# Hybrid transformer layer with three token mixers and routed expert MLP

A Trainium2 kernel in Tile, and a series of changes to it. Each change is traced through the code, then its result is given.

`hybrid` layer-normalises 1024 tokens plus 16 meta tokens, projects them with matmuls over split fp16 operands (`xh`, `xl`, `w_h`, `w_l`), and feeds a gated delta-rule mixer and two attention mixers. The delta-rule loop walks `ORDER`, the meta block and then eight blocks of 128 rows with two chunks each; its PSUM tiles come from `bank`, with three `pp` slots, one `tr` slot and four `ga` slots. In these parts Tile derives the waits between engines from the accesses to each tile. A router then picks four experts per token, and `moe_experts` runs them with semaphores of its own through `take` and `give`. A final `layer_norm` over `accd` writes the output.

## The inputs

The reference program's inputs, by name, type and shape:

~~~text
x: float32 [1, 1024, 1024]
meta_tokens: float32 [16, 1024]
ln_in_g: float32 [1024]
ln_in_b: float32 [1024]
w_in: float32 [1, 1024, 3340]
diff_lambda: float32 [1, 4, 64]
diff_subln_g: float32 [1, 128]
fox_forget_b: float32 [1, 4]
gdn_conv_w: float32 [1, 4, 768]
gdn_a_log: float32 [1, 4]
gdn_dt_bias: float32 [1, 4]
gdn_norm_g: float32 [1, 64]
w_out: float32 [1, 1024, 1024]
ln1_g: float32 [1, 1024]
ln1_b: float32 [1, 1024]
router_w: float32 [1, 1024, 32]
router_b: float32 [1, 32]
expert_w1: float32 [1, 32, 1024, 2048]
expert_b1: float32 [1, 32, 2048]
expert_w2: float32 [1, 32, 1024, 1024]
expert_b2: float32 [1, 32, 1024]
ln2_g: float32 [1, 1024]
ln2_b: float32 [1, 1024]
~~~

## The kernel

This version passes the check below. Parts that the changes do not touch are left out, as marked.

~~~python
import math
from contextlib import ExitStack
import concourse.bass as bass
import concourse.tile as tile
from concourse import mybir
from concourse._compat import with_exitstack
FT = mybir.dt.float32
F16 = mybir.dt.float16
BF = mybir.dt.bfloat16
I32 = mybir.dt.int32
U32 = mybir.dt.uint32
AF = mybir.ActivationFunctionType
OP = mybir.AluOpType
AX = mybir.AxisListType
ds = bass.ds
PSUM = bass.MemoryType.PSUM
DRAM = bass.MemoryType.DRAM
T, D, NM, NT = 1024, 1024, 16, 8
NK = T + NM
NE = 32
ALPHA = 2.0 ** 0.25
MASK = -1e30
LAM0 = 0.2
C_DQ, C_DK, C_DV, C_FQ, C_FK, C_FV, C_FF, C_G, C_GB, C_GZ = 0, 512, 1024, 1536, 1792, 2048, 2304, 2308, 3076, 3084
SX, SW, SQ, SM = 2.0 ** 7, 2.0 ** 8, 2.0 ** 5, 2.0 ** 4
SH = 2.0 ** 10
S1S, S2S = SX * SW, SH * SW
SMW = SM * SW
SS = SQ * SQ
SA = 1.702
NMAX = 512
NPOS = 64
NATIVE = [64, 96]
SPLIT = [128, 192, 256, 320, 384, 448, 512]
CLS = [None] + [(n, 0) for n in NATIVE] + [(n, 1) for n in SPLIT]
NCLS = len(CLS)
def moe_experts(tc, pool, psum, w1, w2, x1d, accd, slot, b1t, item, nitv, ident):
    nc = tc.nc
    NR = 12
    raw = [pool.tile([128, 2048], FT, name=f"raw{i}") for i in range(NR)]
    wh = [pool.tile([128, 2048], F16, name=f"wh{i}") for i in range(4)]
    wl = [pool.tile([128, 2048], F16, name=f"wl{i}") for i in range(4)]
    xs = pool.tile([128, 8, 2, NMAX], F16, name="xs")
    xn = pool.tile([128, 8, 96], FT, name="xn")
    hs = pool.tile([128, 8, 2, NMAX], F16, name="hs")
    hn = pool.tile([128, 8, 96], FT, name="hn")
    xrow = [pool.tile([128, D], FT, name=f"xrow{i}") for i in range(3)]
    ybuf = [pool.tile([128, 512], FT, name=f"ybuf{i}") for i in range(3)]
    gb = [pool.tile([128, NMAX], FT, name=f"gb{i}") for i in range(3)]
    lb = [pool.tile([128, NMAX], FT, name=f"lb{i}") for i in range(3)]
    yT = pool.tile([128, 4, 96], FT, name="yT")
    idxG = pool.tile([128, 4], I32, name="idxG")
    idxS = pool.tile([128, 8], I32, name="idxS")
    bD = pool.tile([128, 16], FT, name="bD")
    bDs = pool.tile([128, 8], FT, name="bDs")
    bA = pool.tile([128, 16], FT, name="bA")
    gD = pool.tile([128, 4], FT, name="gD")
    gDs = pool.tile([128, 4], FT, name="gDs")
    pg = [psum.tile([128, 512], FT, name=f"pg{i}") for i in range(2)]
    pl = [psum.tile([128, 512], FT, name=f"pl{i}") for i in range(2)]
    px = [psum.tile([128, 4, 128], FT, name=f"px{i}") for i in range(2)]
    py = [psum.tile([128, 512], FT, name=f"py{i}") for i in range(2)]
    sem = {}
    def S(name):
        if name not in sem:
            sem[name] = tc.alloc_semaphore(name)
        return sem[name]
    PE, ACT, DVE, POOL, SP = nc.tensor, nc.scalar, nc.vector, nc.gpsimd, nc.sync
    def take(eng, name, n=1):
        eng.wait_ge(S(name), n).then_inc(S(name), -n)
    def give(eng, name, n=1):
        eng.sem_inc(S(name), n)
    def seq(eng, inst):
        name = "self" + str(eng.engine)
        inst.then_inc(S(name), 1)
        take(eng, name)
    gate = slot.bitcast(FT)
    def row(eng, it, f, hi):
        return eng.value_load(item[0:1, ds(it * 4 + f, 1)], min_val=0, max_val=hi)
    def wview(t, kind):
        return t.rearrange("p (k g c) -> p k g c", k=4, g=2)
    def nblk(n):
        return (n + 127) // 128
# ... lines 84 to 162 left out
    def act_T(k):
# ... lines 164 to 168 left out
        for b in range(nblk(n)):
            r = min(128, n - b * 128)
            for kh in range(2):
# ... lines 172 to 174 left out
                ACT.activation(xs[:, kh * 4:kh * 4 + 4, 0, b * 128:b * 128 + r], px[kh][:, :, :r], AF.Copy,
                               scale=SX).then_inc(S("xhready"), 1)
        act_unit(0)
        act_unit(1)
    def act_unit(u):
        take(ACT, f"fullS{u}", 32 if u < 8 else 16)
        ACT.activation(wh[u % 4], raw[u], AF.Copy, scale=SW).then_inc(S("whready"), 1)
    def act_hcopy(n, j):
        take(ACT, "aready")
        ACT.activation(hs[:, j, 0, :n], lb[j % 3][:, :n], AF.Copy, scale=SH / SA).then_inc(S("hready"), 1)
    def act_S1(k):
        n, kind = CLS[k]
        if kind:
            act_unit(2)
        for j in range(8):
            c, jj = divmod(j, 2)
            take(ACT, "plfull")
            ACT.activation(lb[j % 3][:, :n], pl[j % 2][:, :n], AF.Identity, scale=1.0 / S1S if kind else 1.0,
                           bias=bA[:, 8 + j:9 + j]).then_inc(S("plfree"), 1)
            if not kind and jj == 1:
                give(ACT, f"free{2 * c}")
# ... lines 196 to 200 left out
            ACT.activation(gb[j % 3][:, :n], gb[j % 3][:, :n], AF.Silu,
                           scale=SA / S1S if kind else SA).then_inc(S("siready"), 1)
            if kind and j:
                act_hcopy(n, j - 1)
# ... lines 205 to 208 left out
    def act_S2(k, h):
        n, kind = CLS[k]
        if not kind:
            take(ACT, "yTfull")
            give(ACT, f"free{8 + 2 * h}")
            give(ACT, f"free{9 + 2 * h}")
            ACT.activation(yT[:, :, :n], py[0][:, :4 * n].rearrange("p (d n) -> p d n", d=4), AF.Copy,
                           scale=1.0 / SA).then_inc(S("yTready"), 1)
    def dve_T(k):
        if CLS[k] is None:
# ... lines 219 to 237 left out
    def dve_unit(u):
        take(DVE, "whready")
        DVE.scalar_tensor_tensor(wl[u % 4], raw[u], SW, wh[u % 4], op0=OP.mult,
                                 op1=OP.subtract).then_inc(S("wlfull"), 1)
        DVE.engine_nop().then_inc(S(f"free{u}"), 1)
    def dve_hlo(n, j):
        take(DVE, "hready")
        DVE.scalar_tensor_tensor(hs[:, j, 1, :n], lb[j % 3][:, :n], SH / SA, hs[:, j, 0, :n], op0=OP.mult,
                                 op1=OP.subtract).then_inc(S("hsfull"), 1)
    def dve_S1(k):
# ... lines 248 to 250 left out
        for j in range(8):
            g, l = gb[j % 3][:, :n], lb[j % 3][:, :n]
            take(DVE, "pgfull")
            DVE.tensor_scalar(g, pg[j % 2][:, :n], (bDs if kind else bD)[:, j:j + 1], 7.0 * (S1S if kind else 1.0),
                              op0=OP.add, op1=OP.min).then_inc(S("gready"), 1)
            if kind and j < 7:
                dve_unit(j + 3)
# ... lines 258 to 269 left out
    def dve_S2(k, h):
        n, kind = CLS[k]
        for b in range(nblk(n)):
            r = min(128, n - b * 128)
            bank = b % 2 if kind else 1
            v = (h * nblk(n) + b) % 3
            take(DVE, "pyfull")
            take(DVE, f"yfree{v}")
            DVE.tensor_scalar(ybuf[v][:r, :], py[bank][:r, :], (gDs if kind else gD)[:r, b:b + 1], None,
                              op0=OP.mult).then_inc(S(f"yfull{v}"), 1)
            DVE.engine_nop().then_inc(S(f"pyfree{bank}"), 1)
    def pool_gather(k):
        if CLS[k] is None:
# ... lines 283 to 294 left out
    def settle(b):
        POOL.wait_ge(S(f"gdma{b}"), 16)
        POOL.inc_swdge_sem([S(f"gdma{b}")], [16], mode="sub")
        give(POOL, f"xfull{b}")
# ... lines 299 to 340 left out
        def nit(eng):
            return eng.value_load(nitv[0:1, 0:1], min_val=1, max_val=NPOS)
# ... lines 343 to 428 left out
def hybrid(ctx, tc, a, out, dbg=None):
    nc = tc.nc
    PE, ACT, V, G, SP = nc.tensor, nc.scalar, nc.vector, nc.gpsimd, nc.sync
    dbg = dbg or {}
    dram = ctx.enter_context(tc.tile_pool(name="dram", bufs=1, space=DRAM))
    x0d = dram.tile([T, D], FT, name="x0d")
    x1d = dram.tile([T + 128, D], FT, name="x1d")
    accd = dram.tile([T + 128, D], FT, name="accd")
    slotd = dram.tile([128 * 256, 2], I32, name="slotd")
    kp = ctx.enter_context(tc.tile_pool(name="kp", bufs=1, side="left"))
    ident = kp.tile([128, 128], FT, name="ident")
    slot = kp.tile([128, 256, 2], I32, name="slot")
    b1t = kp.tile([128, 512], FT, name="b1t")
    item = kp.tile([1, 4 * (NPOS + 1)], I32, name="item")
    nitv = kp.tile([1, 1], I32, name="nitv")
    mhalf = kp.tile([128, 8], FT, name="mhalf")
    front = ctx.enter_context(ExitStack())
    cp = front.enter_context(tc.tile_pool(name="consts", bufs=1, side="left"))
    def const(shape, name, dt=FT):
        return cp.tile(shape, dt, name=name)
    def bcast(ap, n, p=128):
        return bass.AP(tensor=ap.tensor, offset=ap.offset, ap=[[0, p], [1, n]])
    identb = const([128, 128], "identb", BF)
    triu = const([128, 128], "triu")
    triub = const([128, 128], "triub", BF)
    onesb = const([128, 128], "onesb", BF)
# ... lines 455 to 463 left out
    gsub = const([128, 128], "gsub")
    gnorm = const([128, 64], "gnorm")
    nlam = const([128, 1], "nlam")
    sm4 = const([128, 3, 4], "sm4")
    nega = const([128, 4], "nega")
    cw = const([128, 6, 4], "cw")
    V.memset(mhalf, -0.5)
    with tc.tile_pool(name="ctmp", bufs=1, side="left", reuse_waits="tile") as tp:
        io = tp.tile([128, 128], I32, name="io")
        G.iota(io, pattern=[[1, 128]], base=0, channel_multiplier=-1)
# ... lines 474 to 487 left out
        ior = tp.tile([128, 64], I32, name="ior")
        ioc = tp.tile([128, 64], I32, name="ioc")
# ... lines 490 to 492 left out
        rowf = tp.tile([128, 64], FT, name="rowf")
        colf = tp.tile([128, 64], FT, name="colf")
        V.tensor_copy(rowf, ior)
        V.tensor_copy(colf, ioc)
        gtm = tp.tile([128, 64], FT, name="gtm")
        V.tensor_tensor(gtm, rowf, colf, op=OP.is_gt)
        V.tensor_scalar(mchunk, gtm, MASK, None, op0=OP.mult)
        lt = tp.tile([128, 3, 64], I32, name="lt")
        lf = tp.tile([128, 4, 64], FT, name="lf")
# ... lines 502 to 508 left out
        ios = tp.tile([4, 4, 64], I32, name="ios")
        G.iota(ios, pattern=[[1, 4], [0, 64]], base=0, channel_multiplier=-1)
        V.tensor_scalar(selh, ios, 0.0, None, op0=OP.is_equal)
        iob = tp.tile([128, 4, 128], I32, name="iob")
        G.iota(iob, pattern=[[1, 4], [0, 128]], base=0, channel_multiplier=-1)
        selt = tp.tile([128, 3, 4, 128], FT, name="selt")
# ... lines 515 to 518 left out
        lamv = tp.tile([128, 4, 64], FT, name="lamv")
        SP.dma_start(lamv.rearrange("p a b -> p (a b)"), bcast(a["diff_lambda"], 256))
        lprod = tp.tile([128, 2, 64], FT, name="lprod")
        lv = lamv.rearrange("p (a b) c -> p a b c", b=2)
        V.tensor_mul(lprod, lv[:, :, 0, :], lv[:, :, 1, :])
        lsum = tp.tile([128, 4], FT, name="lsum")
        V.tensor_reduce(lsum[:, 0:2], lprod, axis=AX.X, op=OP.add)
        ACT.activation(lsum[:, 0:2], lsum[:, 0:2], AF.Exp)
        V.tensor_sub(lsum[:, 2:3], lsum[:, 0:1], lsum[:, 1:2])
        V.tensor_scalar(nlam, lsum[:, 2:3], LAM0, -1.0, op0=OP.add, op1=OP.mult)
        SP.dma_start(gsub, bcast(a["diff_subln_g"], 128))
        V.tensor_scalar(gsub, gsub, 1.0 - LAM0, None, op0=OP.mult)
        SP.dma_start(gnorm, bcast(a["gdn_norm_g"], 64))
        for i, nm in enumerate(("fox_forget_b", "gdn_a_log", "gdn_dt_bias")):
            SP.dma_start(sm4[:, i, :], bcast(a[nm], 4))
        ACT.activation(nega, sm4[:, 1, :], AF.Exp)
        V.tensor_scalar(nega, nega, -1.0, None, op0=OP.mult)
        zero = tp.tile([128, D], FT, name="zero")
# ... lines 537 to 540 left out
        G.iota(slot[:, :, 0], pattern=[[0, 256]], base=T, channel_multiplier=1)
        SP.dma_start(slotd.rearrange("(p c) f -> p (c f)", p=128), slot.rearrange("p c f -> p (c f)"))
    def rsqrt(o, i, scale, e):
        G.tensor_scalar(o, i, scale, e, op0=OP.mult, op1=OP.add)
        G.tensor_tensor(o, o, mhalf[:o.shape[0], 0:o.shape[1]], op=OP.pow)
    def layer_norm(pool, o, x, p, e, g, b, eng):
        st = pool.tile([128, 2, 6], FT, name="lnst", bufs=3)
        mv = pool.tile([128, 4], FT, name="lnmv", bufs=3)
        for h in range(2):
            V.bn_stats(st[:p, h, :], x[:p, h * 512:(h + 1) * 512])
        V.bn_aggr(mv[:p, 0:2], st[:p].rearrange("p a b -> p (a b)"))
        rsqrt(mv[:p, 2:3], mv[:p, 1:2], 1.0, e)
        V.tensor_scalar(mv[:p, 3:4], mv[:p, 0:1], mv[:p, 2:3], -1.0, op0=OP.mult, op1=OP.mult)
        ACT.activation(o[:p], x[:p], AF.Identity, scale=mv[:p, 2:3], bias=mv[:p, 3:4])
        eng.tensor_mul(o[:p], o[:p], g[:p])
        eng.tensor_add(o[:p], o[:p], b[:p])
    keep = front.enter_context(tc.tile_pool(name="keep", bufs=1, side="left", reuse_waits="tile"))
    dqs = [keep.tile([128, 4, NK], F16, name=f"dqs{i}") for i in range(2)]
    dks = [keep.tile([128, 4, NK], F16, name=f"dks{i}") for i in range(2)]
    fqs = [keep.tile([128, 2, NK], F16, name=f"fqs{i}") for i in range(2)]
    fks = [keep.tile([128, 2, NK], F16, name=f"fks{i}") for i in range(2)]
    zg = keep.tile([128, NT, 256], FT, name="zg")
    cumb = keep.tile([128, NK], BF, name="cumb")
    gts = keep.tile([128, 9, 12], FT, name="gts")
    proj = ExitStack()
    ps = proj.enter_context(tc.tile_pool(name="ps", bufs=1, space=PSUM))
    xp = proj.enter_context(tc.tile_pool(name="xp", bufs=1, side="right"))
    xh = xp.tile([128, 8, NK], F16, name="xh")
    xl = xp.tile([128, 8, NK], F16, name="xl")
    wp = proj.enter_context(tc.tile_pool(name="wp", bufs=2, side="right"))
    gdn = ExitStack()
    def bank(tag):
        return ps.tile([128, 512], FT, name=tag, tag=tag, bufs={"pp": 3, "tr": 1, "ga": 4}[tag])
    ROWS = [128] * NT + [NM]
    ORDER = [8] + list(range(NT))
    def load_w(c0, n):
        wr = wp.tile([128, 8, 132], FT, name="wr")
        SP.dma_start(wr[:, :, :n], a["w_in"][0, :, c0:c0 + n].rearrange("(k p) c -> p k c", p=128))
        w_h = wp.tile([128, 8, 132], F16, name="w_h")
        w_l = wp.tile([128, 8, 132], F16, name="w_l")
        ACT.activation(w_h[:, :, :n], wr[:, :, :n], AF.Copy, scale=SW)
        V.scalar_tensor_tensor(w_l[:, :, :n], wr[:, :, :n], SW, w_h[:, :, :n], op0=OP.mult, op1=OP.subtract)
        return w_h, w_l
    SEG = ((0, 352), (352, 352), (704, 336))
    def proj_cm(c0, use):
        w_h, w_l = load_w(c0, 128)
        for s0, n in SEG:
            pp = bank("pp")
            for k in range(8):
                PE.matmul(pp[:, :n], w_h[:, k, :128], xh[:, k, s0:s0 + n], start=k == 0, stop=False)
                PE.matmul(pp[:, :n], w_h[:, k, :128], xl[:, k, s0:s0 + n], start=False, stop=False)
                PE.matmul(pp[:, :n], w_l[:, k, :128], xh[:, k, s0:s0 + n], start=False, stop=k == 7)
            use(pp, s0, n)
    def proj_tm(c0, n, use):
        w_h, w_l = load_w(c0, n)
        for t in ORDER:
            p = ROWS[t]
            pp = bank("pp")
            sl = slice(t * 128, t * 128 + p)
            for k in range(8):
                PE.matmul(pp[:p, :n], xh[:, k, sl], w_h[:, k, :n], start=k == 0, stop=False)
                PE.matmul(pp[:p, :n], xh[:, k, sl], w_l[:, k, :n], start=False, stop=False)
                PE.matmul(pp[:p, :n], xl[:, k, sl], w_h[:, k, :n], start=False, stop=k == 7)
            use(pp, t, p)
    with tc.tile_pool(name="lnp", bufs=2, side="right") as lp:
        cwn = lp.tile([4, 768], FT, name="cwn", bufs=1)
        SP.dma_start(cwn, a["gdn_conv_w"][0])
        pc = bank("tr")
        for c in range(6):
            PE.transpose(pc[:, c * 4:c * 4 + 4], cwn[:, c * 128:(c + 1) * 128], ident[:4, :4])
        V.tensor_copy(cw.rearrange("p a b -> p (a b)"), pc[:, :24])
        gin = lp.tile([128, D], FT, name="gin", bufs=1)
        bin_ = lp.tile([128, D], FT, name="bin", bufs=1)
        SP.dma_start(gin, bcast(a["ln_in_g"], D))
        SP.dma_start(bin_, bcast(a["ln_in_b"], D))
        for t in ORDER:
            p = ROWS[t]
            xt = lp.tile([128, D], FT, name="xt", bufs=3)
            SP.dma_start(xt[:p], a["meta_tokens"] if t == 8 else a["x"][0, t * 128:(t + 1) * 128, :])
            s = lp.tile([128, D], FT, name="s0")
# ... lines 621 to 624 left out
            for h in range(2):
                pt = bank("ga").rearrange("p (a b) -> p a b", a=4)
                for q in range(4):
                    PE.transpose(pt[:, q, :p], s[:p, (4 * h + q) * 128:(4 * h + q + 1) * 128], ident[:p, :p])
                ACT.activation(hi[:, 4 * h:4 * h + 4, :], pt[:, :, :p], AF.Copy, scale=SX)
                V.scalar_tensor_tensor(lo[:, 4 * h:4 * h + 4, :], pt[:, :, :p], SX, hi[:, 4 * h:4 * h + 4, :],
                                       op0=OP.mult, op1=OP.subtract)
    cvp = gdn.enter_context(tc.tile_pool(name="cvp", bufs=1, side="right", reuse_waits="tile"))
    cv = cvp.tile([128, 6, NK], FT, name="cv")
    with tc.tile_pool(name="cip", bufs=2, side="right", reuse_waits="tile") as vp:
        for c in range(6):
            cin = vp.tile([128, NK + 3], FT, name="cin")
            V.memset(cin[:, 0:3], 0.0)
            def use(pp, s0, n):
                r = min(n, T - s0)
                ACT.activation(cin[:, 3 + NM + s0:3 + NM + s0 + r], pp[:, :r], AF.Copy, scale=1.0 / S1S)
                if r < n:
                    ACT.activation(cin[:, 3:3 + NM], pp[:, r:n], AF.Copy, scale=1.0 / S1S)
            proj_cm(C_G + c * 128, use)
            y = cv[:, c, :]
            V.tensor_scalar(y, cin[:, 0:NK], cw[:, c, 0:1], None, op0=OP.mult)
            for k in range(1, 4):
                V.scalar_tensor_tensor(y, cin[:, k:k + NK], cw[:, c, k:k + 1], y, op0=OP.mult, op1=OP.add)
            ACT.activation(y, y, AF.Silu)
    gp = gdn.enter_context(tc.tile_pool(name="gp", bufs=1, side="right", reuse_waits="tile"))
    V.memset(gts, 0.0)
    def use_gb(pp, t, p):
        ACT.activation(gts[:p, t, 0:8], pp[:p, 0:8], AF.Copy, scale=1.0 / S1S)
        if t < 8:
            ACT.activation(zg[:p, t, 0:124], pp[:p, 8:132], AF.Copy, scale=1.0 / S1S)
    def use_gz(pp, t, p):
        if t < 8:
            ACT.activation(zg[:p, t, 124:256], pp[:p, 0:132], AF.Copy, scale=1.0 / S1S)
    proj_tm(C_GB, 132, use_gb)
    proj_tm(C_GZ + 124, 132, use_gz)
    for t in range(NT):
        ACT.activation(zg[:, t, :], zg[:, t, :], AF.Silu)
        z4 = zg[:, t, :].rearrange("p (h d) -> p h d", h=4)
        G.tensor_tensor(z4, z4, gnorm[:, None, :].to_broadcast([128, 4, 64]), op=OP.mult)
    gw = keep.tile([128, 6, 9, 4], FT, name="gw")
    beta, gg, lgf = gw[:, 0], gw[:, 1], gw[:, 2]
    def log1pexp(x):
        u = keep.tile([128, 9, 4], FT, name="lpu", bufs=2)
        w = keep.tile([128, 9, 4], FT, name="lpw", bufs=2)
        l = keep.tile([128, 9, 4], FT, name="lpl", bufs=2)
        ACT.activation(u, x, AF.Abs)
        ACT.activation(u, u, AF.Exp, scale=-1.0)
        V.tensor_scalar(w, u, 1.0, None, op0=OP.add)
        ACT.activation(l, w, AF.Ln)
        V.scalar_tensor_tensor(w, w, -1.0, u, op0=OP.add, op1=OP.subtract)
        V.tensor_sub(l, l, w)
        return l
    ACT.activation(gw[:, 3], gts[:, :, 0:4], AF.Exp, scale=-1.0)
    V.tensor_scalar(gw[:, 3], gw[:, 3], 1.0, None, op0=OP.add)
    V.reciprocal(beta, gw[:, 3])
    V.tensor_tensor(gw[:, 4], gts[:, :, 4:8], sm4[:, 2, None, :].to_broadcast([128, 9, 4]), op=OP.add)
    l = log1pexp(gw[:, 4])
    V.scalar_tensor_tensor(l, gw[:, 4], 0.0, l, op0=OP.max, op1=OP.add)
    V.tensor_tensor(gg, l, nega[:, None, :].to_broadcast([128, 9, 4]), op=OP.mult)
    V.memset(gg[:, 8, :], 0.0)
    V.tensor_tensor(gg[:NM, 8, :], l[:NM, 8, :], nega[:NM], op=OP.mult)
    gc = keep.tile([128, 9, 4], FT, name="gc")
    eg = keep.tile([128, 9, 4], FT, name="eg")
    kdf = keep.tile([128, 9, 4], FT, name="kdf")
    bg = keep.tile([128, 9, 4], FT, name="bg")
    ngc = keep.tile([128, 9, 4], FT, name="ngc")
    cd = keep.tile([128, 9, 2, 2], FT, name="cd")
    ggf = gg.rearrange("p a b -> p (a b)")
    pc = bank("tr")
    PE.matmul(pc[:, 0:36], cincl, ggf, start=True, stop=True)
    PE.matmul(pc[:, 64:100], cblk, ggf, start=True, stop=True)
    V.tensor_copy(gc, pc[:, 0:36].rearrange("p (a b) -> p a b", b=4))
    V.tensor_scalar(ngc, gc, -1.0, None, op0=OP.mult)
    V.tensor_tensor(kdf, pc[:, 64:100].rearrange("p (a b) -> p a b", b=4), gc, op=OP.subtract)
    ACT.activation(eg, gc, AF.Exp)
    ACT.activation(kdf, kdf, AF.Exp)
    V.tensor_mul(bg, beta, eg)
    gct = gp.tile([4, 9, 128], FT, name="gct")
    for t in range(9):
        pc = bank("tr")
        PE.matmul(pc[:4, :128], gg[:, t, :], cincl, start=True, stop=True)
        V.tensor_copy(gct[:, t, :], pc[:4, :128])
    pc = bank("tr")
    for t in range(9):
        gx = gp.tile([128, 2, 2, 64], FT, name="gx", bufs=2)
        G.tensor_copy(gx, gg[:, t, :].rearrange("p (a b) -> p a b", b=2)[:, :, :, None].to_broadcast([128, 2, 2, 64]))
        for q in range(2):
            o = (t * 2 + q) * 2
            PE.matmul(pc[:, o:o + 2], gx[:, q].rearrange("p a b -> p (a b)"), cblk[:, 0:128:64], start=True, stop=True)
    ACT.activation(cd.rearrange("p a b c -> p (a b c)"), pc[:, 0:36], AF.Exp)
    def hd(x):
        return x.rearrange("p (h d) -> p h d", d=64)
    def per_head(x, t, p):
        return x[:p, t, :, None].to_broadcast([p, 4, 64])
    states = [gp.tile([128, 2, 128], FT, name=f"state{i}") for i in range(2)]
    for x in states:
        V.memset(x, 0.0)
    state, nst = states[0], 1
    for t in ORDER:
        p = ROWS[t]
        cl, nch = (NM, 1) if t == 8 else (64, 2)
        q0 = 0 if t == 8 else NM + t * 128
        units = [(c, h) for h in range(4) for c in range(nch)]
        def blk(x, c, h):
            return x[c * 64:c * 64 + cl, h, :cl]
        def vw(x):
            return x[:p, :, :cl]
        pqk, pv = bank("ga"), bank("ga")
        for c in range(6):
            o = (pqk, pv)[c // 4][:p, (c % 4) * 128:(c % 4 + 1) * 128]
            PE.transpose(o, cv[:, c, q0:q0 + p], ident)
        sq = gp.tile([128, 512], FT, name="sq")
        ACT.activation(sq[:p], pqk[:p], AF.Square)
        rs = gp.tile([128, 8], FT, name="rs", bufs=2)
# ... lines 739 to 741 left out
        qk = gp.tile([128, 8, 64], FT, name="qk", bufs=2)
        V.tensor_tensor(qk[:p], hd(pqk[:p]), rs[:p, :, None].to_broadcast([p, 8, 64]), op=OP.mult)
        qn, kn = qk[:p, 0:4], qk[:p, 4:8]
        vb = gp.tile([128, 4, 64], FT, name="vb", bufs=2)
        V.tensor_tensor(vb[:p], hd(pv[:p, :256]), per_head(beta, t, p), op=OP.mult)
        kb = gp.tile([128, 4, 64], FT, name="kb")
        qd = gp.tile([128, 4, 64], FT, name="qd")
        kbg = gp.tile([128, 4, 64], FT, name="kbg", bufs=2)
        kd = gp.tile([128, 4, 64], FT, name="kd", bufs=2)
        G.tensor_tensor(kb[:p], kn, per_head(beta, t, p), op=OP.mult)
        G.tensor_tensor(qd[:p], qn, per_head(eg, t, p), op=OP.mult)
        G.tensor_tensor(kbg[:p], kn, per_head(bg, t, p), op=OP.mult)
        G.tensor_tensor(kd[:p], kn, per_head(kdf, t, p), op=OP.mult)
        pk = bank("ga").rearrange("p (a b) -> p a b", a=4)
        pq = bank("ga").rearrange("p (a b) -> p a b", a=4)
        for pt, srcs in ((pk, (kn, kb[:p])), (pq, (qn, qd[:p]))):
            for j, s in enumerate(srcs):
# ... lines 759 to 761 left out
        kT = gp.tile([128, 4, 128], FT, name="kT")
        qT = gp.tile([128, 4, 128], FT, name="qT", bufs=2)
        ACT.copy(kT[:, :, :p], pk[:, :, :p])
        V.tensor_copy(qT[:, :, :p], pq[:, :, :p])
        def head(x, j, c, h):
            r = (h % 2) * 64
            return x[r:r + 64, 2 * j + h // 2, c * 64:c * 64 + cl]
# ... lines 769 to 773 left out
        PE.matmul(vw(pd), identb[:p, :p], mchunk[:p, None, :cl].to_broadcast([p, 4, cl]), start=True, stop=False)
        for c, h in units:
            PE.matmul(blk(pd, c, h), selh[:, h, :cl], gct[:, t, c * 64:c * 64 + cl], start=False,
                      stop=h == 3)
        dt = gp.tile([128, 4, 64], FT, name="dt")
        for h in range(4):
            ACT.activation(dt[:p, h, :cl], pd[:p, h, :cl], AF.Exp, bias=ngc[:p, t, h:h + 1])
        ak = gp.tile([128, 2, 4, 64], FT, name="ak", bufs=2)
        at, kq = ak[:, 0], ak[:, 1]
        for par in range(2):
            V.tensor_tensor(ak[:p, :, par::2, :cl], pa[par][:p, :, :, :cl],
                            dt[:p, None, par::2, :cl].to_broadcast([p, 2, 2, cl]), op=OP.mult)
        def masked(s):
            am = gp.tile([128, 4, 64], FT, name="am", bufs=2)
            G.tensor_tensor(vw(am), vw(at), lmask[:p, s, None, :cl].to_broadcast([p, 4, cl]), op=OP.mult)
            return am
        tt = gp.tile([128, 4, 64], FT, name="tt", bufs=3)
        V.tensor_tensor(vw(tt), identc[:p, None, :cl].to_broadcast([p, 4, cl]), vw(masked(0)), op=OP.subtract)
        pt = bank("ga")[:, 0:256].rearrange("p (h d) -> p h d", h=4)
        for c, h in units:
            PE.matmul(blk(pt, c, h), blk(tt, c, h), identc[c * 64:c * 64 + cl, :cl], start=True, stop=True)
        ti = gp.tile([128, 4, 64], FT, name="ti", bufs=3)
        ACT.copy(vw(ti), vw(pt))
        nlev = 4 if t == 8 else 6
        for s in range(1, nlev):
            am = masked(s)
            px = bank("ga")[:, 0:256].rearrange("p (h d) -> p h d", h=4)
            for c, h in units:
                PE.matmul(blk(px, c, h), blk(am, c, h), blk(ti, c, h), start=True, stop=True)
            xx = gp.tile([128, 4, 64], FT, name="xx", bufs=2)
            ACT.copy(vw(xx), vw(px))
            pt = bank("ga").rearrange("p (a h d) -> p a h d", a=2, h=4)
            for c, h in units:
                PE.matmul(blk(pt[:, 0], c, h), blk(xx, c, h), blk(tt, c, h), start=True, stop=True)
            if s < nlev - 1:
                for c, h in units:
                    PE.matmul(blk(pt[:, 1], c, h), blk(tt, c, h), blk(xx, c, h), start=True, stop=True)
                tn = gp.tile([128, 4, 64], FT, name="ti", bufs=3)
                V.tensor_tensor(vw(tn), vw(ti), vw(pt[:, 1]), op=OP.subtract)
                ti = tn
            tn = gp.tile([128, 4, 64], FT, name="tt", bufs=3)
            V.tensor_tensor(vw(tn), vw(tt), vw(pt[:, 0]), op=OP.subtract)
            tt = tn
        pu = bank("tr")
        for c, h in units:
            b = c * 64
            PE.matmul(pu[b:b + cl, h * 64:h * 64 + 64], blk(tt, c, h), vb[b:b + cl, h, :], start=True, stop=True)
        uu = gp.tile([128, 256], FT, name="uu", bufs=2)
        wT = gp.tile([128, 2, 128], FT, name="wT", bufs=2)
        ACT.copy(uu[:p], pu[:p, 0:256])
        for c in range(nch):
            pw = bank("ga")[:, 0:256].rearrange("p (a b) -> p a b", a=2)
            b = c * 64
            for h in range(4):
                r = (h % 2) * 64
                PE.matmul(pw[r:r + 64, h // 2, :cl], kbg[b:b + cl, h, :], blk(tt, c, h), start=True, stop=True)
            V.tensor_copy(wT[:, :, b:b + cl], pw[:, :, :cl])
        po = bank("ga")
        for c in range(nch):
            b = c * 64
            rows = slice(b, b + cl)
            pn = bank("ga")
            for q in range(2):
                PE.matmul(pn[rows, q * 128:q * 128 + 128], wT[:, q, rows], state[:, q, :], start=True, stop=True)
                if t < 8:
                    PE.matmul(po[rows, q * 128:q * 128 + 128], qT[:, 2 + q, rows], state[:, q, :],
                              start=q == 0, stop=False)
            vn = gp.tile([128, 256], FT, name="vn", bufs=2)
            V.tensor_tensor(vn[rows], uu[rows], pn[rows, 0:256], op=OP.subtract)
            pst = pn[:, 256:384].rearrange("p (a d) -> p a d", a=2)
            for h in range(4):
                r = (h % 2) * 64
                PE.matmul(pst[r:r + 64, h // 2, :], kd[rows, h, :], vn[rows, h * 64:h * 64 + 64], start=True, stop=True)
            if t < 8:
                for h in range(4):
# ... lines 849 to 857 left out
        if t < 8:
            so = gp.tile([128, 256], FT, name="so")
            ACT.activation(so, po[:, 0:256], AF.Square)
            ro = gp.tile([128, 4], FT, name="ro", bufs=2)
            V.tensor_reduce(ro, hd(so), axis=AX.X, op=OP.add)
            rsqrt(ro, ro, 1.0 / 64, 1e-6)
            on = gp.tile([128, 4, 64], FT, name="on")
            V.tensor_tensor(on, hd(po[:, 0:256]), ro[:, :, None].to_broadcast([128, 4, 64]), op=OP.mult)
            G.tensor_mul(hd(zg[:, t, :]), hd(zg[:, t, :]), on)
    def use_qk(dst, c):
        def use(pp, s0, n):
            hi, lo = dst[0][:, c, s0:s0 + n], dst[1][:, c, s0:s0 + n]
            ACT.activation(hi, pp[:, :n], AF.Copy, scale=SQ / S1S)
            V.scalar_tensor_tensor(lo, pp[:, :n], SQ / S1S, hi, op0=OP.mult, op1=OP.subtract)
        return use
# ... lines 873 to 879 left out
    vpool = front.enter_context(tc.tile_pool(name="vpool", bufs=1, side="left", reuse_waits="tile"))
    vd = vpool.tile([128, 9, 512], FT, name="vd")
    vf = vpool.tile([128, 9, 256], FT, name="vf")
    def use_v(dst, c, gates=False):
        def use(pp, t, p):
            ACT.activation(dst[:p, t, c * 128:(c + 1) * 128], pp[:p, 0:128], AF.Copy, scale=1.0 / S1S)
            if gates:
                ACT.activation(gts[:p, t, 8:12], pp[:p, 128:132], AF.Copy, scale=1.0 / S1S)
        return use
# ... lines 889 to 892 left out
    with tc.tile_pool(name="cump", bufs=1, side="right", reuse_waits="tile") as up:
        cum = up.tile([4, NK], FT, name="cum")
        cs = up.tile([4, 2, NK], FT, name="cs")
# ... lines 896 to 916 left out
    ap = att.enter_context(tc.tile_pool(name="ap", bufs=1, side="left", reuse_waits="tile"))
    aps = att.enter_context(tc.tile_pool(name="aps", bufs=1, space=PSUM, reuse_waits="tile"))
    wop = att.enter_context(tc.tile_pool(name="wo", bufs=1, side="right", reuse_waits="tile"))
    def pbank(tag):
        return aps.tile([128, 512], FT, name=tag, tag=tag, bufs=2)
    woh = wop.tile([128, 8, D], F16, name="woh")
    wol = wop.tile([128, 8, D], F16, name="wol")
    with tc.tile_pool(name="wop", bufs=2, side="right", reuse_waits="tile") as wo:
        for k in range(8):
            wr = wo.tile([128, D], FT, name="wor")
# ... lines 927 to 930 left out
    op_ = ops.enter_context(tc.tile_pool(name="op", bufs=1, side="right", reuse_waits="tile"))
    g1 = op_.tile([128, D], FT, name="g1")
    b1 = op_.tile([128, D], FT, name="b1")
    SP.dma_start(g1, bcast(a["ln1_g"], D))
    SP.dma_start(b1, bcast(a["ln1_b"], D))
    rw = op_.tile([128, 8, NE], FT, name="rw")
    SP.dma_start(rw, a["router_w"][0].rearrange("(k p) e -> p k e", p=128))
    rb = op_.tile([128, NE], FT, name="rb")
    SP.dma_start(rb, bcast(a["router_b"], NE))
    b2 = op_.tile([NE, D], FT, name="b2")
    SP.dma_start(b2, a["expert_b2"][0])
    iot = op_.tile([128, NE], FT, name="iot")
    ioi = op_.tile([128, NE], I32, name="ioi")
    G.iota(ioi, pattern=[[1, NE]], base=0, channel_multiplier=0)
    V.tensor_copy(iot, ioi)
    ioe = op_.tile([128, 4], I32, name="ioe")
    csel = None
    ESC = 0.125 / SS
    def scores(i, q, kk, r, bias_h):
        R = 128 * (i + 1)
        S = aps.tile([128, 1024], FT, name="S", bufs=2)
# ... lines 952 to 969 left out
        mx = ap.tile([128, 4], FT, name="mx", bufs=6)
        P = ap.tile([128, NK], FT, name="P", bufs=4)
# ... lines 972 to 983 left out
    def weighted(i, P, v, c0, n, o):
        PT = ap.tile([128, 9, 128], FT, name="PT", bufs=2)
# ... lines 986 to 1001 left out
    def ev(o, i):
        evc[0] += 1
        if evc[0] % 2:
            ACT.copy(o, i)
        else:
            V.tensor_copy(o, i)
    for i in reversed(range(NT)):
        s0 = op_.tile([128, D], FT, name="s0r")
        SP.dma_start(s0, x0d[i * 128:(i + 1) * 128, :])
        mix = ap.tile([128, 768], FT, name="mix", bufs=2)
        pod = pbank("po")
        r0i = ap.tile([128, 8], FT, name="r0i", bufs=2)
        rms = ap.tile([128, 4], FT, name="rms", bufs=2)
        for h in range(4):
# ... lines 1016 to 1021 left out
            c = ap.tile([128, 2], FT, name="cc", bufs=4)
# ... lines 1023 to 1036 left out
        sqd = ap.tile([128, 512], FT, name="sqd")
# ... lines 1038 to 1047 left out
        mh = op_.tile([128, 8, 128], F16, name="mh")
        ml = op_.tile([128, 8, 128], F16, name="ml")
# ... lines 1050 to 1058 left out
        x1 = op_.tile([128, D], FT, name="x1", bufs=2)
# ... lines 1060 to 1069 left out
        x1T = op_.tile([128, 8, 128], FT, name="x1T")
# ... lines 1071 to 1078 left out
        lg = op_.tile([128, NE], FT, name="lg", bufs=2)
        V.tensor_add(lg, pl[:, 0:NE], rb)
        tv = op_.tile([128, 8], FT, name="tv", bufs=2)
        tix = op_.tile([128, 8], U32, name="tix", bufs=2)
        V.max(out=tv, in_=lg)
        V.max_index(out=tix, in_max=tv, in_values=lg)
        gt = op_.tile([128, 8], FT, name="gt", bufs=2)
# ... lines 1086 to 1089 left out
        idf = op_.tile([128, 4], FT, name="idf", bufs=2)
        V.tensor_copy(idf, tix[:, 0:4])
        oh = op_.tile([128, 4, NE], FT, name="oh", bufs=2)
        V.tensor_tensor(oh, iot[:, None, :].to_broadcast([128, 4, NE]), idf[:, :, None].to_broadcast([128, 4, NE]),
                        op=OP.is_equal)
        gs = op_.tile([128, 4, NE], FT, name="gs", bufs=2)
        V.tensor_tensor(gs, oh, gt[:, 0:4, None].to_broadcast([128, 4, NE]), op=OP.mult)
        Gd = op_.tile([128, 2, NE], FT, name="Gd", bufs=2)
        V.tensor_reduce(Gd[:, 0, :], gs.rearrange("p k e -> p e k"), axis=AX.X, op=OP.add)
        V.tensor_reduce(Gd[:, 1, :], oh.rearrange("p k e -> p e k"), axis=AX.X, op=OP.add)
        sel = op_.tile([128, NE], BF, name="sel", bufs=2)
# ... lines 1101 to 1104 left out
        cn = op_.tile([128, NE], BF, name="csel", bufs=2)
# ... lines 1106 to 1111 left out
        pf = op_.tile([128, 4], FT, name="pf", bufs=2)
        V.tensor_reduce(pf, gs, axis=AX.X, op=OP.add)
        pi = op_.tile([128, 4, 4], I32, name="pi", bufs=2)
# ... lines 1115 to 1120 left out
        pay = op_.tile([128, 4, 2], I32, name="pay", bufs=2)
# ... lines 1122 to 1127 left out
        GT = op_.tile([NE, 128], FT, name="GT", bufs=2)
# ... lines 1129 to 1136 left out
    cnt = kp.tile([128, NE], FT, name="cnt")
# ... lines 1138 to 1141 left out
    ip = att.enter_context(tc.tile_pool(name="ip", bufs=1, side="right", reuse_waits="tile"))
    SP.dma_start(slot.rearrange("p c f -> p (c f)"), slotd.rearrange("(p c) f -> p (c f)", p=128))
    b1n = ip.tile([NE, 2048], FT, name="b1n")
# ... lines 1145 to 1149 left out
    it = ip.tile([128, 16, 64], FT, name="it")
    iti = ip.tile([128, 4, 64], I32, name="iti")
    vals = ip.tile([64, 3], FT, name="vals")
    col = ip.tile([64, 8], FT, name="col")
    coli = ip.tile([64, 4], I32, name="coli")
# ... lines 1155 to 1190 left out
    for f in range(3):
        PE.matmul(pl[0:1, 64 + f * 64:128 + f * 64], vals[:, f:f + 1], it[:64, 7], start=True, stop=True)
        V.tensor_copy(item[0:1, f:4 * NPOS:4], pl[0:1, 64 + f * 64:128 + f * 64])
    V.tensor_scalar(it[0:1, 8], nr[0:1], 0.0, None, op0=OP.is_gt)
    nf = ip.tile([1, 2], FT, name="nf")
# ... lines 1196 to 1207 left out
    with tc.tile_pool(name="mp", bufs=1, side="left") as mp, tc.tile_pool(name="mps", bufs=1, space=PSUM) as mps:
        moe_experts(tc, mp, mps, a["expert_w1"][0], a["expert_w2"][0], x1d, accd, slot, b1t, item, nitv, ident)
    with tc.tile_pool(name="fp", bufs=1, side="left") as fp:
        g2 = fp.tile([128, D], FT, name="g2")
        b2l = fp.tile([128, D], FT, name="b2l")
        SP.dma_start(g2, bcast(a["ln2_g"], D))
        SP.dma_start(b2l, bcast(a["ln2_b"], D))
        for t in range(NT):
            y = fp.tile([128, D], FT, name="y", bufs=4)
            SP.dma_start(y, accd[t * 128:(t + 1) * 128, :])
            o = fp.tile([128, D], FT, name="o", bufs=4)
            layer_norm(fp, o, y, 128, 1e-5, g2, b2l, G if t % 2 else V)
            SP.dma_start(out[0, t * 128:(t + 1) * 128, :], o)
_INS = ['x', 'meta_tokens', 'ln_in_g', 'ln_in_b', 'w_in', 'diff_lambda', 'diff_subln_g', 'fox_forget_b', 'gdn_conv_w',
        'gdn_a_log', 'gdn_dt_bias', 'gdn_norm_g', 'w_out', 'ln1_g', 'ln1_b', 'router_w', 'router_b', 'expert_w1',
        'expert_b1', 'expert_w2', 'expert_b2', 'ln2_g', 'ln2_b']
_OUTS = [((1, 1024, 1024), 'float32')]
def kernel(**inputs):
# ... lines 1226 to 1232 left out
    for name in _INS:
        arr = _np.ascontiguousarray(inputs[name])
        arrays[f"in_{name}_dram"] = arr
        args[name] = nc.dram_tensor(f"in_{name}_dram", arr.shape, _mybir.dt.from_np(arr.dtype),
                                    kind="ExternalInput").ap()
    shape, dtype = _OUTS[0]
    out = nc.dram_tensor("out_0_dram", shape, _mybir.dt.from_np(_np.dtype(dtype)), kind="ExternalOutput").ap()
    with _tile.TileContext(nc) as tc:
# ... lines 1241 to 1244 left out
~~~

## The check

Each version is built for the chip and then run in the instruction-level simulator with its race detector on. The run must end, and the outputs must be finite and agree with the reference within bounds. A version can fail by a data race (a PSUM bank conflict among them), a semaphore race, a deadlock, NaN or inf, wrong values, a read of memory that it has not written, or a refusal by the build. The simulator fills memory that was never written with NaN and refuses most reads of bytes that still belong to an earlier tile. Tile gives a tile its slot at its first write; tiles of one tag take their slots in the order in which the code first writes them, while other ready work may be reordered; a deadlock over slots is found when the kernel is built.

## Change 1, to the kernel above

This one passes the check and is taken as given; some later changes start from it.

~~~diff
--- before.py
+++ after.py
@@ -34,6 +34,11 @@
 SPLIT = [128, 192, 256, 320, 384, 448, 512]
 CLS = [None] + [(n, 0) for n in NATIVE] + [(n, 1) for n in SPLIT]
 NCLS = len(CLS)
+def silu_factor(nc, e, x):
+    nc.scalar.activation(e, x, AF.Exp, scale=-1.0)
+    nc.vector.tensor_scalar(e, e, 1e18, None, op0=OP.min)
+    nc.scalar.activation(e, e, AF.Ln, bias=1.0)
+    nc.scalar.activation(e, e, AF.Exp, scale=-1.0)
 def moe_experts(tc, pool, psum, w1, w2, x1d, accd, slot, b1t, item, nitv, ident):
     nc = tc.nc
     NR = 12
@@ -441,13 +446,14 @@
     b1t = kp.tile([128, 512], FT, name="b1t")
     item = kp.tile([1, 4 * (NPOS + 1)], I32, name="item")
     nitv = kp.tile([1, 1], I32, name="nitv")
-    mhalf = kp.tile([128, 8], FT, name="mhalf")
+    epsc = kp.tile([128, 4], FT, name="epsc")
     front = ctx.enter_context(ExitStack())
     cp = front.enter_context(tc.tile_pool(name="consts", bufs=1, side="left"))
     def const(shape, name, dt=FT):
         return cp.tile(shape, dt, name=name)
     def bcast(ap, n, p=128):
         return bass.AP(tensor=ap.tensor, offset=ap.offset, ap=[[0, p], [1, n]])
+    ACT.preload_act_table_set("natural_log_exp_and_others")
     identb = const([128, 128], "identb", BF)
     triu = const([128, 128], "triu")
     triub = const([128, 128], "triub", BF)
@@ -467,7 +473,10 @@
     sm4 = const([128, 3, 4], "sm4")
     nega = const([128, 4], "nega")
     cw = const([128, 6, 4], "cw")
-    V.memset(mhalf, -0.5)
+    eps = {}
+    for i, e in enumerate((1e-5, 1e-6, 1e-5 * SMW ** 2)):
+        V.memset(epsc[:, i:i + 1], e)
+        eps[e] = epsc[:, i:i + 1]
     with tc.tile_pool(name="ctmp", bufs=1, side="left", reuse_waits="tile") as tp:
         io = tp.tile([128, 128], I32, name="io")
         G.iota(io, pattern=[[1, 128]], base=0, channel_multiplier=-1)
@@ -541,8 +550,8 @@
         G.iota(slot[:, :, 0], pattern=[[0, 256]], base=T, channel_multiplier=1)
         SP.dma_start(slotd.rearrange("(p c) f -> p (c f)", p=128), slot.rearrange("p c f -> p (c f)"))
     def rsqrt(o, i, scale, e):
-        G.tensor_scalar(o, i, scale, e, op0=OP.mult, op1=OP.add)
-        G.tensor_tensor(o, o, mhalf[:o.shape[0], 0:o.shape[1]], op=OP.pow)
+        ACT.activation(o, i, AF.Ln, scale=scale, bias=eps[e][:o.shape[0]])
+        ACT.activation(o, o, AF.Exp, scale=-0.5)
     def layer_norm(pool, o, x, p, e, g, b, eng):
         st = pool.tile([128, 2, 6], FT, name="lnst", bufs=3)
         mv = pool.tile([128, 4], FT, name="lnmv", bufs=3)
@@ -645,7 +654,9 @@
             V.tensor_scalar(y, cin[:, 0:NK], cw[:, c, 0:1], None, op0=OP.mult)
             for k in range(1, 4):
                 V.scalar_tensor_tensor(y, cin[:, k:k + NK], cw[:, c, k:k + 1], y, op0=OP.mult, op1=OP.add)
-            ACT.activation(y, y, AF.Silu)
+            e = vp.tile([128, NK], FT, name="cve")
+            silu_factor(nc, e, y)
+            G.tensor_mul(y, y, e)
     gp = gdn.enter_context(tc.tile_pool(name="gp", bufs=1, side="right", reuse_waits="tile"))
     V.memset(gts, 0.0)
     def use_gb(pp, t, p):
@@ -656,11 +667,6 @@
         if t < 8:
             ACT.activation(zg[:p, t, 124:256], pp[:p, 0:132], AF.Copy, scale=1.0 / S1S)
     proj_tm(C_GB, 132, use_gb)
-    proj_tm(C_GZ + 124, 132, use_gz)
-    for t in range(NT):
-        ACT.activation(zg[:, t, :], zg[:, t, :], AF.Silu)
-        z4 = zg[:, t, :].rearrange("p (h d) -> p h d", h=4)
-        G.tensor_tensor(z4, z4, gnorm[:, None, :].to_broadcast([128, 4, 64]), op=OP.mult)
     gw = keep.tile([128, 6, 9, 4], FT, name="gw")
     beta, gg, lgf = gw[:, 0], gw[:, 1], gw[:, 2]
     def log1pexp(x):
@@ -712,6 +718,13 @@
             o = (t * 2 + q) * 2
             PE.matmul(pc[:, o:o + 2], gx[:, q].rearrange("p a b -> p (a b)"), cblk[:, 0:128:64], start=True, stop=True)
     ACT.activation(cd.rearrange("p a b c -> p (a b c)"), pc[:, 0:36], AF.Exp)
+    proj_tm(C_GZ + 124, 132, use_gz)
+    for t in range(NT):
+        e = gp.tile([128, 256], FT, name="ze", bufs=2)
+        silu_factor(nc, e, zg[:, t, :])
+        G.tensor_mul(zg[:, t, :], zg[:, t, :], e)
+        z4 = zg[:, t, :].rearrange("p (h d) -> p h d", h=4)
+        G.tensor_tensor(z4, z4, gnorm[:, None, :].to_broadcast([128, 4, 64]), op=OP.mult)
     def hd(x):
         return x.rearrange("p (h d) -> p h d", d=64)
     def per_head(x, t, p):
@@ -1208,6 +1221,7 @@
     with tc.tile_pool(name="mp", bufs=1, side="left") as mp, tc.tile_pool(name="mps", bufs=1, space=PSUM) as mps:
         moe_experts(tc, mp, mps, a["expert_w1"][0], a["expert_w2"][0], x1d, accd, slot, b1t, item, nitv, ident)
     with tc.tile_pool(name="fp", bufs=1, side="left") as fp:
+        ACT.preload_act_table_set("natural_log_exp_and_others")
         g2 = fp.tile([128, D], FT, name="g2")
         b2l = fp.tile([128, D], FT, name="b2l")
         SP.dma_start(g2, bcast(a["ln2_g"], D))
~~~

## Change 2, to the kernel above

~~~diff
--- before.py
+++ after.py
@@ -814,10 +814,14 @@
             tn = gp.tile([128, 4, 64], FT, name="tt", bufs=3)
             V.tensor_tensor(vw(tn), vw(tt), vw(pt[:, 0]), op=OP.subtract)
             tt = tn
-        pu = bank("tr")
+        pu = bank("ga")
         for c, h in units:
             b = c * 64
             PE.matmul(pu[b:b + cl, h * 64:h * 64 + 64], blk(tt, c, h), vb[b:b + cl, h, :], start=True, stop=True)
+        pw = pu[:, 256:512].rearrange("p (a b) -> p a b", a=2)
+        for c, h in units:
+            b, r = c * 64, (h % 2) * 64
+            PE.matmul(pw[r:r + 64, h // 2, b:b + cl], kbg[b:b + cl, h, :], blk(tt, c, h), start=True, stop=True)
         uu = gp.tile([128, 256], FT, name="uu", bufs=2)
         wT = gp.tile([128, 2, 128], FT, name="wT", bufs=2)
         ACT.copy(uu[:p], pu[:p, 0:256])
~~~

The change moves `pu` to the `ga` tag and computes the `kbg` by `tt` products into `pu[:, 256:512]`, ahead of the existing per-chunk `pw` loop, which stays. Two things are to be checked: whether `start=True` on the added matmuls leaves the sums already in `pu[:, 0:256]` valid, and whether every `ga` tile live around `pu` can be released before its slot is needed again.

The products in `pu[:, 0:256]` are single matmuls with `start=True, stop=True`. The added matmuls also start, which clears written-bits over the bank in the quadrants they write but changes no data outside columns 256:512. Nothing accumulates onto the earlier sums again, so the flags leave them valid.

Before `pu`, the level loop's `px` is read by `ACT.copy(vw(xx), vw(px))` and `pt` by the subtractions into `tn`; neither reader needs `pu`. `pu` needs only its matmuls and the copy into `uu`. Its slot, one of four, comes free without a later `ga` tile.

What fails is the order among the added writes. The contraction rows start at `b = c * 64`, while the output partitions start at `r = (h % 2) * 64`. At `t = 0` units (0, 0) and (1, 0) are consecutive: row tiles 0 and 64, both writing partitions 0-63 of one bank, 64 columns each. The Trainium skill (TensorE: Matmul & The Clock Gate) shows matmuls of different row tiles overlapping, starting about 4 ns apart. No wait separates these two, so they race on the bank.

Verdict: it fails with a data race.

Result: the version failed with a data race.

~~~text
PsumBankConflict: PSUM bank conflict (core 0): PE WRITE(ga_2091) and the earlier PE WRITE(ga_2091) both use PSUM bank 2, partitions 0-31, and nothing orders them: the earlier instruction is PE instruction #2394 and engine PE is only synchronized with PE instructions through #2375. PSUM collision: two Tensor Engine matmuls from different row tiles (stationary operands at SBUF partitions 0 and 64, tiling mode 64x64) write the same PSUM bank quadrant (partitions 0-63 and 0-63) without ordering. The PE array runs different row tiles of one tiling mode concurrently; on trn2 this is NRT error 1004 (PSUM_COLLISION) at 4 or more fp32 columns per matmul and silently wrong sums at 1-2 columns. Order the two with a semaphore wait, or put them on different banks. (neuron-cc's scheduler fences such pairs, in a pass concourse does not run; Tile serializes the accesses to each PSUM bank.)
[cut]
~~~

## Change 3, on top of change 1

~~~diff
--- before.py
+++ after.py
@@ -1221,7 +1221,6 @@
     with tc.tile_pool(name="mp", bufs=1, side="left") as mp, tc.tile_pool(name="mps", bufs=1, space=PSUM) as mps:
         moe_experts(tc, mp, mps, a["expert_w1"][0], a["expert_w2"][0], x1d, accd, slot, b1t, item, nitv, ident)
     with tc.tile_pool(name="fp", bufs=1, side="left") as fp:
-        ACT.preload_act_table_set("natural_log_exp_and_others")
         g2 = fp.tile([128, D], FT, name="g2")
         b2l = fp.tile([128, D], FT, name="b2l")
         SP.dma_start(g2, bcast(a["ln2_g"], D))
~~~

The change removes the `preload_act_table_set` call at the start of the `fp` block, which follows `moe_experts`. Two things are to be checked: whether the `Ln` and `Exp` activations of `rsqrt` in the final `layer_norm` run with a table set that contains them, and whether nothing else in the `fp` block relies on the removed call for its ordering or its values.

After `moe_experts`, whose `AF.Silu` activations use the scalar engine's tables, the final `layer_norm` calls `rsqrt`, which issues `AF.Ln` and `AF.Exp`. The removed call named the set that holds both. The Trainium skill (ScalarE: Activation LUTs) states that a compiler pass puts a table load before every activation that needs one. The same page lists identity in every set, which covers the `AF.Identity` of `layer_norm`. The two activations therefore still find their tables.

The call takes a set name and no tile, so it produced no value and no access for another instruction to wait on. The chain in the block runs through tiles: `V.bn_stats` into `st`, `V.bn_aggr` into `mv[:p, 0:2]`, both `rsqrt` activations into `mv[:p, 2:3]`, `V.tensor_scalar` into `mv[:p, 3:4]`, then the `Identity` activation, the two `eng` operations on `o` and the store to `out`. Tile orders each step by those accesses. The bias `eps[1e-5]` lies in `epsc`, set at the top in the still open pool `kp`. Values and order are unchanged.

Verdict: it passes the check.

Result: the version passed the check.

## Change 4, on top of change 1

~~~diff
--- before.py
+++ after.py
@@ -654,9 +654,7 @@
             V.tensor_scalar(y, cin[:, 0:NK], cw[:, c, 0:1], None, op0=OP.mult)
             for k in range(1, 4):
                 V.scalar_tensor_tensor(y, cin[:, k:k + NK], cw[:, c, k:k + 1], y, op0=OP.mult, op1=OP.add)
-            e = vp.tile([128, NK], FT, name="cve")
-            silu_factor(nc, e, y)
-            G.tensor_mul(y, y, e)
+            ACT.activation(y, y, AF.Silu)
     gp = gdn.enter_context(tc.tile_pool(name="gp", bufs=1, side="right", reuse_waits="tile"))
     V.memset(gts, 0.0)
     def use_gb(pp, t, p):
~~~

The change replaces `silu_factor` and the `G.tensor_mul` on the convolution output with one in-place `AF.Silu` activation and drops the tile `cve`. Two things are to be checked: whether the right table set is active for this `Silu` and for the `Exp` and `Ln` activations around it, and whether each `cv[:, c, :]` is final before the `PE.transpose` calls read it.

Inside the loop over `c`, the scalar engine now runs `AF.Copy` from `load_w` and `use` and one `AF.Silu`; copy is in every table set. The preloaded set was chosen for `Exp` and `Ln`, and a `Silu` outside the active set would give garbage, but the compiler's pass places a table load before each activation that needs one. The same holds on the way back, at `ACT.activation(gw[:, 3], gts[:, :, 0:4], AF.Exp, scale=-1.0)`. Each switch costs time, about 2.7 µs, and changes no value.

`y = cv[:, c, :]` is written by `V.tensor_scalar`, updated by three `V.scalar_tensor_tensor` calls, then replaced in place by `Silu`, element by element over 1040 columns. `x * sigmoid(x)` is what `silu_factor` and the multiply formed. All are accesses to tile `cv`, so Tile makes `Silu` wait for the last update and `PE.transpose(o, cv[:, c, q0:q0 + p], ident)` wait for `Silu`. The reads span 0:16 for `t = 8` and end at 16 + 896 + 128 = 1040 for `t = 7`, all final. `cve` served only the removed lines.

Verdict: it passes the check.

Result: the version passed the check.

## Change 5, to the kernel above

~~~diff
--- before.py
+++ after.py
@@ -656,11 +656,6 @@
         if t < 8:
             ACT.activation(zg[:p, t, 124:256], pp[:p, 0:132], AF.Copy, scale=1.0 / S1S)
     proj_tm(C_GB, 132, use_gb)
-    proj_tm(C_GZ + 124, 132, use_gz)
-    for t in range(NT):
-        ACT.activation(zg[:, t, :], zg[:, t, :], AF.Silu)
-        z4 = zg[:, t, :].rearrange("p (h d) -> p h d", h=4)
-        G.tensor_tensor(z4, z4, gnorm[:, None, :].to_broadcast([128, 4, 64]), op=OP.mult)
     gw = keep.tile([128, 6, 9, 4], FT, name="gw")
     beta, gg, lgf = gw[:, 0], gw[:, 1], gw[:, 2]
     def log1pexp(x):
~~~

The change removes the `use_gz` projection and the loop that applies `Silu` and `gnorm` to `zg`, leaving the `use_gb` projection in place. Two things are to be checked: whether every column of `zg[:, t, :]` is written before `G.tensor_mul` multiplies it by `on`, and whether `zg` carries the `Silu` and `gnorm` factors by the time of that multiply.

`zg` is `[128, NT, 256]`. `use_gb` copies `pp[:p, 8:132]` into `zg[:p, t, 0:124]`, which is 124 columns. The other 132 columns, 124:256, are the destination of `use_gz`, and the diff deletes its call `proj_tm(C_GZ + 124, 132, use_gz)`; only the definition stays. `ORDER` begins with `t = 8`, which skips the branch `if t < 8`. At `t = 0`, `G.tensor_mul(hd(zg[:, t, :]), hd(zg[:, t, :]), on)` takes all four heads of 64 columns as an input. Head 0 and 60 columns of head 1 were written; 4 columns of head 1 and all of heads 2 and 3 were not. The simulator refuses that read. On a chip those bytes would be whatever lay there, so the gate would be wrong as well.

The deleted loop was also where `AF.Silu` and `gnorm` were applied to `zg`. Columns 0:124 therefore reach the multiply as the raw projection, a second fault. It would show only when the finished output is compared, while the unwritten read stops the run at this multiply.

Verdict: it reads memory that it has not written, or goes out of bounds.

Result: the version read memory that it had not written, or went out of bounds.

~~~text
RuntimeError: Attempt to read data for sbuf tensor zg_209 (id: 54) accessed memory that's partially uninitialized
~~~
